# A change to a kernel

A Trainium2 kernel in raw Bass. Each change is traced through the code before it is run; then its result is given, and at the end why.

## The inputs

From the reference program:

~~~python
D_MODEL = 1024
BATCH = 1
SEQ = 512
DEPTH = 2
DEC_BATCH = 8
DEC_SEQ = 8
PAST_LEN = 2048
PAGE_SIZE = 128
HEAD_DIM = 64
MIX_WIDTH = D_MODEL
NSA_HEADS = 8
NSA_KV_HEADS = 2
NSA_GROUP = NSA_HEADS // NSA_KV_HEADS
NSA_WIDTH = NSA_HEADS * HEAD_DIM
KV_W = NSA_KV_HEADS * HEAD_DIM
CONV_CH = MIX_WIDTH - NSA_WIDTH
N_BRANCH = 3
CMP_BLOCK = 32
CMP_STRIDE = 16
CMP_HIDDEN = 128
SEL_BLOCK = 64
N_SELECT = 16
WINDOW = 512
CONV_WIDTH = 31
D_FF = 2816
FFN_CONV_WIDTH = 3
ROPE_THETA = 10000.0
EPS = 1e-6
Q_BLOCK = 128
GATE_COLS = NSA_HEADS * N_BRANCH
IN_COLS = NSA_WIDTH + 6 * KV_W + GATE_COLS + 2 * CONV_CH
kernel_name = "hymba_nsa_conformer_convffn_step"
~~~

The reference program's inputs, by name, type and shape:

~~~text
x_prompt: float32 [1, 512, 1024]
x_sample: float32 [8, 8, 1024]
cache_k_cmp: float32 [2, 160, 128, 2, 64]
cache_v_cmp: float32 [2, 160, 128, 2, 64]
cache_k_slc: float32 [2, 160, 128, 2, 64]
cache_v_slc: float32 [2, 160, 128, 2, 64]
state_k_win: float32 [2, 8, 512, 2, 64]
state_v_win: float32 [2, 8, 512, 2, 64]
state_conv: float32 [2, 8, 30, 512]
state_ffn_conv: float32 [2, 8, 2, 2816]
page_table: int32 [8, 16]
attn_norm: float32 [2, 1024]
w_in: float32 [2, 1024, 2328]
q_norm: float32 [2, 64]
k_norm: float32 [2, 3, 64]
kc_norm: float32 [2, 64]
cmp_pos: float32 [2, 32, 64]
cmp_w1_k: float32 [2, 2048, 128]
cmp_w2_k: float32 [2, 128, 64]
cmp_w1_v: float32 [2, 2048, 128]
cmp_w2_v: float32 [2, 128, 64]
conv_w: float32 [2, 31, 512]
conv_b: float32 [2, 512]
conv_ln_g: float32 [2, 512]
conv_ln_b: float32 [2, 512]
w_out: float32 [2, 1024, 1024]
ffn_norm: float32 [2, 1024]
w_up: float32 [2, 1024, 5632]
ffn_conv_w: float32 [2, 3, 2816]
ffn_conv_b: float32 [2, 2816]
w_down: float32 [2, 2816, 1024]
~~~

## The kernel

This version passes the check below. Parts that the changes do not touch are left out, as marked.

~~~python
from collections import defaultdict
from contextlib import ExitStack
import concourse.bass as bass
import numpy as np
from concourse import mybir
F32 = mybir.dt.float32
BF16 = mybir.dt.bfloat16
I32 = mybir.dt.int32
U32 = mybir.dt.uint32
ALU = mybir.AluOpType
ACT = mybir.ActivationFunctionType
X = mybir.AxisListType.X
ds = bass.ds
P = 128
DM, SEQ, DEPTH, DB, DS, PAST, PAGE = 1024, 512, 2, 8, 8, 2048, 128
HD, NH, NKV, G = 64, 8, 2, 4
CC = 512
DFF = 2816
WIN, CW, FW = 512, 31, 3
# ... lines 20 to 24 left out
NS = DB * DS
NT = SEQ + NS
HN = NT // 2
KD = DM // P
CT = CC // P
FT = DFF // P
# ... lines 31 to 42 left out
XSEG = CW - 1 + DS
XS0 = CW - 1 + SEQ
XW = XS0 + DB * XSEG
FSEG = FW - 1 + DS
FS0 = FW - 1 + SEQ
FWD = FS0 + DB * FSEG
FO_W = FWD - (FW - 1)
# ... lines 50 to 88 left out
def host_layouts(a):
# ... lines 90 to 98 left out
    w_up = a["w_up"].reshape(DEPTH, KD, P, 2, FT, P).transpose(0, 4, 3, 2, 1, 5)
# ... lines 100 to 113 left out
    hist = np.zeros((DEPTH, P, CT, DB, XSEG), f)
# ... lines 115 to 126 left out
def build(nc, I, O):
    ctx = ExitStack()
    with ctx:
# ... lines 130 to 132 left out
        catT = sb("catT", [P, KD, NT])
        XC = sb("XC", [P, CT, XW])
        WR = sb("WR", [P, 4, KD, P])
        rA = sb("rA", [P, KD * NT])
        rB = sb("rB", [P, 2 * FT * P])
        rC = sb("rC", [P, FT * NT])
        rD = sb("rD", [P, 8192])
# ... lines 140 to 167 left out
        ps = ctx.enter_context(nc.psum_tensor("ps", [P, 8, 512], F32))
        PV, FP = par[:, PV0:FP0], par[:, FP0:GN0]
        Gn, kcg, w2 = par[:, GN0:KG0], par[:, KG0:W20], par[:, W20:PARW]
        hT = rA[:, :].rearrange("p (k n) -> p k n", k=KD)
        WD = rB[:, :].rearrange("p (s n) -> p s n", s=2)
        Z = rC[:, 0:5 * QKVC].rearrange("p (t c) -> p t c", t=5)
        o = 5 * QKVC
        QT = rC[:, o:o + G * NT].rearrange("p (g n) -> p g n", g=G)
        o += G * NT
        KT = rC[:, o:o + 2 * NT].rearrange("p (b n) -> p b n", b=2)
        o += 2 * NT
# ... lines 179 to 187 left out
        DG = rD[:, 0:CW * P]
        kvc = [rD[:, 0:4096], rC[:, 0:4096]]
        actT = rC[:, :].rearrange("p (f n) -> p f n", f=FT)
        lowf = catT[0:64, 0:2, :].rearrange("p k n -> p (k n)")[:, 0:NCAND * NCAND]
# ... lines 192 to 196 left out
        S = rA[0:64, 0:2704]
        KwT = [rA[:, 2704:3216], XC[:, 0, CW - 1:XS0]]
        vwin = [rA[:, 3216:3728], XC[:, 1, CW - 1:XS0]]
        VN = [rA[0:DS, 3728:3984], XC[0:DS, 2, CW - 1:CW - 1 + 2 * P]]
        ksT, vsl = rB[:, 0:2048], rB[:, 2048:4096]
        PTS = rB[:, 4096:4096 + 23 * 64].rearrange("p (k n) -> p k n", k=23)
        w1 = [rD[:, 4096 + 2048 * i:6144 + 2048 * i].rearrange("p (j m) -> p j m", j=16) for i in range(2)]
        sq2 = [rD[:, 576 * i:576 * (i + 1)] for i in range(2)]
        nrs = rD[:, 1152:1728]
        gth = [rD[:, 2304 + 576 * i:2880 + 576 * i] for i in range(2)]
        GBf = [rD[:, 594 * i:594 * (i + 1)] for i in range(2)]
# ... lines 208 to 223 stand in the diff
            seen_of = defaultdict(int)
            def count(name, k=1):
                seen_of[name] += k
                return sh[name], seen_of[name]
            return seen_of, count
        def halves(ap):
            return ap.rearrange("p (a n) -> p a n", a=2)
        def flat(ap):
            return ap.rearrange("p a n -> p (a n)")
        block = ctx.enter_context(nc.Block())
        @block.sync
        def _(sp):
            seen_of, count = counter()
            def ring(s, src):
                seen_of["unit_made"] += 1
# ... lines 239 to 244 stand in the diff
                return [sp.value_load(pgs[0:1, b * 16 + g:b * 16 + g + 1], min_val=0, max_val=NPOOL - 1) for g in range(16)]
            def fetch_cmp(l, b, at):
                for g, page in enumerate(at):
                    sp.dma_start(kvc[b % 2][:, 256 * g:256 * (g + 1)],
                                 I["kvc"][l, ds(page, 1)].rearrange("a p e -> (a p) e")).then_inc(sh["kv_in"], 16)
            def fetch_window(l, b):
                q = b % 2
                sp.dma_start(KwT[q], I["kwT"][l, b]).then_inc(sh[f"win_in{q}"], 16)
                sp.dma_start(vwin[q], I["state_v_win"][l, b].rearrange("(p j) h d -> p (j h d)", j=4)).then_inc(sh[f"win_in{q}"], 16)
                sp.dma_start(VN[q][:, 0:P], O["s_v_slc"][l, b].rearrange("s h d -> s (h d)")).then_inc(sh[f"win_in{q}"], 16)
                sp.dma_start(VN[q][:, P:2 * P], O["s_v_win"][l, b, WIN - DS:WIN].rearrange("s h d -> s (h d)")).then_inc(sh[f"win_in{q}"], 16)
            def fetch_keys(l, b, at):
                for g, page in enumerate(at):
                    sp.dma_start(ksT[:, P * g:P * (g + 1)],
                                 I["ksT"][l, ds(page, 1)].rearrange("a p e -> (a p) e")).then_inc(sh["ks_in"], 16)
            def down(l, m):
                sp.dma_start(WD[:, m % 2], I["w_down"][l, m]).then_inc(sh[f"wd_in{m % 2}"], 16)
            for i in range(4):
                sp.dma_start(xT[:, 2 * i:2 * i + 2, :], I["x"][:, 2 * i:2 * i + 2, :]).then_inc(sh[f"x_in{i}"], 16)
            sp.dma_start(pgs[:, :], I["page_table"].rearrange("b m -> (b m)").rearrange("(a n) -> a n", a=1)).then_inc(sh["pages_in"], 16)
            for l in range(DEPTH):
                for s in range(4):
                    ring(s, I["w_glu"][l, s])
                if l:
                    sp.wait_ge(*count("down_made", KD))
# ... lines 270 to 273 left out
                sp.dma_start(rD[:, 4096:8192], I["w1"][l]).then_inc(sh["w1_in"], 16)
                for s in range(4):
                    ring(s, I["w_glu"][l, 4 + s])
                for ch in range(2, NCH):
                    sp.wait_ge(*count("z_made", 5))
                    qkv(l, ch)
                sp.wait_ge(*count("z_made", 10))
                sp.wait_ge(*count("glu_done", CT))
                sp.dma_start(O["uc"][l], XC[:, :, SEQ:XW]).then_inc(sh["uc_out"], 16)
                for s in range(4):
                    ring(s, I["w_out"][l, s])
                sp.wait_ge(sh["pages_in"], 16)
                sp.wait_ge(*count("pe_conv_made"))
                first = pages(0)
                fetch_cmp(l, 0, first)
                fetch_keys(l, 0, first)
                sp.wait_ge(*count("conv_made", CT - 1))
                sp.wait_ge(*count("uc_out", 16))
                if l + 1 < DEPTH:
                    sp.dma_start(XC[:, :, XS0:XW], I["hist"][l + 1].rearrange("p (c n) -> p c n", c=CT)).then_inc(sh["hist_in"], 16)
# ... lines 294 to 300 left out
                for b in range(DB):
                    if b:
                        sp.wait_ge(*count("pv_done"))
                    if b + 1 < DB:
                        fetch_window(l, b + 1)
                        sp.wait_ge(*count("slc_made"))
                        fetch_keys(l, b + 1, later)
                    if b + 2 < DB:
                        later = pages(b + 2)
                        sp.wait_ge(*count("hid_made", 2))
                        fetch_cmp(l, b + 2, later)
# ... lines 312 to 323 stand in the diff
                for m in range(2, KD):
                    sp.wait_ge(sh["down_made"], l * KD + m - 1)
                    down(l, m)
            for k in range(KD):
                sp.wait_ge(sh["x_upd"], (DEPTH * 2 - 1) * KD + k + 1)
                sp.dma_start(O["y"][:, k, :], xT[:, k, :]).then_inc(sh["y_out"], 16)
            sp.wait_ge(sh["y_out"], 16 * KD)
        @block.gpsimd
        def _(pool):
            seen_of, count = counter()
            pool.memset(ones[:, :], 1.0).then_inc(sh["const_ok"], 1)
            pool.memset(nhalf[:, :], -0.5).then_inc(sh["const_ok"], 1)
            pool.memset(flat(QB[:, :, :]), 0.0).then_inc(sh["const_ok"], 1)
            pool.memset(XC[:, :, 0:CW - 1], 0.0).then_inc(sh["const_ok"], 1)
# ... lines 338 to 344 left out
            def gather_values(l, b):
                gather(vsl, I["cache_v_slc"].rearrange("l n (c j) h d -> (l n c) (j h d)", j=CHUNK), chunks(l, b), "vs_in")
# ... lines 347 to 350 left out
            def layer(l):
# ... lines 352 to 355 left out
                pool.wait_ge(*count("z_made", 20))
# ... lines 357 to 372 left out
                if l == 0:
                    for d, s in (("s_k_win", "state_k_win"), ("s_v_win", "state_v_win")):
                        pool.dma_start(O[d].rearrange("l b w h d -> (l b) (w h d)")[:, 0:(WIN - DS) * P],
                                       I[s].rearrange("l b w h d -> (l b) (w h d)")[:, DS * P:WIN * P]).then_inc(sh["bulk_out"], 16)
# ... lines 377 to 382 left out
                pool.wait_ge(*count("h_made", 2 * KD))
# ... lines 384 to 386 left out
                for f in range(FT):
                    pool.wait_ge(*count("gb_ready"))
                    gb = GBf[f % 2]
                    pool.tensor_copy(FS[:, f, 0:2], gb[:, FS0 - 2:FS0])
                    pool.tensor_copy(FS[:, f, 2:18].rearrange("p (b n) -> p b n", b=DB),
                                     gb[:, FS0:FWD].rearrange("p (b n) -> p b n", b=DB)[:, :, FSEG - 2:FSEG]).then_inc(sh["fs_saved"], 1)
                pool.wait_ge(sh["fs_saved"], (l + 1) * FT)
                pool.dma_start(O["ff"][l], flat(FS)).then_inc(sh["ff_out"], 16)
# ... lines 395 to 400 left out
        def _(pe):
            mm, tr = pe.matmul, pe.transpose
            seen_of, count = counter()
            pe.wait_ge(sh["const_ok"], 4)
            def square_sum(k, bank, bufs, n):
                pe.wait_ge(*count("sq_made"))
                for hf in range(2):
                    ins = mm(ps[:, bank + hf, 0:HN], ones[:, :], bufs[k % 2][:, hf * HN:(hf + 1) * HN], start=k == 0, stop=k == n - 1)
                ins.then_inc(sh["sq_summed"], 1)
# ... lines 410 to 417 left out
            def ring_unit(n, rhs, bank, each=None):
                pe.wait_ge(*count(f"wr_in{n % 4}", 16))
                return unit(flat(WR[:, n % 4]), rhs, bank, each=each)
            def glu(l):
                for n in range(2 * CT):
                    if n % 2 == 0 and n >= 4:
                        pe.wait_ge(*count("glu_done"))
                    ring_unit(n, hT, 2 * (n % 4), "h_made" if n == 0 else None).then_inc(sh["unit_made"], 1)
                pe.wait_ge(*count("glu_done", 2))
            def project(l):
                for ch in range(NCH):
                    pe.wait_ge(*count(f"wd_in{ch % 2}", 16))
                    for t, m in TT:
                        if ch:
                            pe.wait_ge(*count("z_kept"))
# ... lines 433 to 435 left out
                        ins.then_inc(sh["z_made"], 1)
# ... lines 437 to 441 left out
                pe.wait_ge(*count("z_kept", 5))
            def convolve(l):
# ... lines 444 to 450 left out
                for c in range(CT):
                    pe.wait_ge(*count("conv_made" if c < CT - 1 else "pe_conv_kept"))
                    for hf in range(2):
                        ins = mm(ps[:, 5 + hf, 0:HN], ones[:, :], catT[:, CT + c, hf * HN:(hf + 1) * HN], start=c == 0, stop=c == CT - 1)
                ins.then_inc(sh["mu_made"], 1)
# ... lines 456 to 481 left out
            def keys_T(nb, bank):
                pe.wait_ge(*count("kn_made"))
                tr(ps[:, bank, 384:384 + nb], KN[0:nb, :], ident[0:nb, 0:nb]).then_inc(sh["kct_made"], 1)
# ... lines 485 to 513 left out
            def prompt(l):
                def scores(u):
# ... lines 516 to 523 left out
                    mm(ps[:, 4, 64 * (u % 2):64 * (u % 2) + NCP], q, KcT[2][hp, 0:NCP], start=True, stop=True).then_inc(sh["sc_made"], 1)
                def turn_p(u):
# ... lines 526 to 528 left out
                    for e, (o, cnt) in enumerate(((0, t + 1), (512, t + 1), (1024, 1))):
                        seen_of["pt_kept"] += 1
                        if seen_of["pt_kept"] > 2:
                            pe.wait_ge(sh["pt_kept"], seen_of["pt_kept"] - 2)
# ... lines 533 to 536 left out
                def weigh(u, base):
# ... lines 538 to 541 left out
                    if seen_of["o_kept"] > 1:
                        pe.wait_ge(sh["o_kept"], seen_of["o_kept"] - 1)
# ... lines 544 to 547 left out
                    mm(out, Vc[2][0:NCP, :], pt[0:NCP, 8, :], start=False, stop=True).then_inc(sh["o_made"], 1)
# ... lines 549 to 559 left out
                pe.wait_ge(sh["o_kept"], seen_of["o_kept"])
            def decode(l):
# ... lines 562 to 566 left out
                for b in range(DB):
# ... lines 568 to 574 left out
                    mm(rows[:, 7, 0:DS], QB[:, b, :], KT[:, 0, new], start=True, stop=True)
                    mm(rows[:, 7, DS:2 * DS], QB[:, b, :], KT[:, 1, new], start=True, stop=True)
                    mm(rows[:, 5, 16:16 + NCS], QB[:, b, :], KcT[b % 2][:, 0:NCS], start=True, stop=True).then_inc(sh["small_made"], 1)
                    pe.wait_ge(*count(f"win_in{b % 2}", 64))
                    mm(rows[:, 6, :], QB[:, b, :], KwT[b % 2], start=True, stop=True).then_inc(sh["win_made"], 1)
                    selected(b, 2)
                    seen_of["s_kept"] += 1
                    if seen_of["s_kept"] > 1:
                        pe.wait_ge(sh["s_kept"], seen_of["s_kept"] - 1)
                    selected(b, 3).then_inc(sh["slc_made"], 1)
                    pe.wait_ge(*count("pc_ready"))
                    mm(ps[0:NCS, 5, 256:320], S[:, 2576:2576 + NCS], grp[:, :], start=True, stop=True).then_inc(sh["pct_made"], 1)
                    pe.wait_ge(*count("pct_kept"))
                    mm(rows[:, 5, 320:320 + NCAND], PcT[0:NCS, :], ov[0:NCS, :], start=True, stop=True).then_inc(sh["imp_made"], 1)
# ... lines 589 to 591 left out
                    pe.wait_ge(*count("s_ready"))
                    for e in range(3):
# ... lines 594 to 599 left out
                        ins.then_inc(sh["st_made"], 1)
                    if b + 1 < DB:
                        sample_second(0)
                    pe.wait_ge(*count("st_kept", 3))
                    pe.wait_ge(*count("vs_in", 16))
                    out = ps[:, 3, 0:64]
                    for j in range(16):
                        mm(out, vsl[:, j * P:(j + 1) * P], PTS[:, j, :], start=j == 0, stop=False)
                    for j in range(4):
                        mm(out, vwin[b % 2][:, j * P:(j + 1) * P], PTS[:, 16 + j, :], start=False, stop=False)
                    for n in range(2):
                        mm(out, VN[b % 2][:, n * P:(n + 1) * P], PTS[0:DS, 20 + n, :], start=False, stop=False)
                    mm(out, Vc[b % 2][0:NCS, :], PTS[0:NCS, 22, :], start=False, stop=True).then_inc(sh["pv_done"], 1)
                    if b + 1 < DB:
                        sample_second(1)
                        keys_T(NCS, 4)
                pe.wait_ge(sh["s_kept"], seen_of["s_kept"])
                pe.wait_ge(*count("conv_done", 4))
            def mix(l):
                for n in range(KD):
                    if n >= 3:
                        pe.wait_ge(*count("x_upd"))
                    ring_unit(n, catT, 2 * (n % 3)).then_inc(sh["unit_made"], 1)
                    if n:
                        square_sum(n - 1, 6, sq2, KD)
# ... lines 625 to 635 stand in the diff
                for m in range(KD):
                    pe.wait_ge(*count(f"wd_in{m % 2}", 16))
                    if m >= 2:
                        pe.wait_ge(*count("x_upd"))
                    if m == 0:
                        for f in range(FT):
                            pe.wait_ge(*count("act_done"))
                            for hf in range(2):
                                ins = mm(ps[:, hf, 0:HN], WD[:, 0, f * P:(f + 1) * P], actT[:, f, hf * HN:(hf + 1) * HN],
                                         start=f == 0, stop=f == FT - 1)
                    else:
                        ins = unit(WD[:, m % 2], actT, 2 * (m % 2), FT)
                    ins.then_inc(sh["down_made"], 1)
# ... lines 649 to 652 left out
                pe.wait_ge(*count("x_upd", 2))
# ... lines 654 to 677 left out
        def _(act):
            seen_of, count = counter()
            def copy(out, in_):
                return act.activation(out, in_, ACT.Copy)
            act.dma_start(par[:, :], I["par"][0]).then_inc(sh["par_in"], 16)
            act.dma_start(XC[:, :, XS0:XW], I["hist"][0].rearrange("p (c n) -> p c n", c=CT)).then_inc(sh["hist_in"], 16)
            for dst, name in ((ident, "c_ident"), (rope, "c_rope"), (causal, "c_causal"), (cmpm, "c_cmpm"),
                              (seen, "c_seen"), (winm, "c_winm"), (newm, "c_newm"), (ov, "c_ov"), (sub, "c_sub"), (grp, "c_grp")):
                act.dma_start(dst[:, :], I[name]).then_inc(sh["const_in"], 16)
            act.dma_start(lowf, I["c_lower"]).then_inc(sh["const_in"], 16)
            act.dma_start(pgi[:, :], I["chunk_pages"]).then_inc(sh["const_in"], 16)
            def square(k, buf, src):
                if k >= 2:
                    act.wait_ge(*count("sq_summed"))
                act.activation(buf[k % 2], src, ACT.Square).then_inc(sh["sq_made"], 1)
# ... lines 693 to 695 left out
            def glu(l):
                for c in range(CT):
                    act.wait_ge(*count("unit_made", 2))
                    if c >= 2:
                        act.wait_ge(*count("glu_done"))
                    b0 = 4 * (c % 2) + 2
                    act.activation(halves(gth[c % 2]), ps[:, b0:b0 + 2, 0:HN], ACT.Tanh, scale=0.5).then_inc(sh["glu_gate"], 1)
# ... lines 703 to 711 left out
            def middle(l):
                for ch in range(NCH):
                    for t, m in TT:
                        act.wait_ge(*count("z_made"))
                        copy(Z[0:m, t, ch * CHW:(ch + 1) * CHW], ps[0:m, t, 0:CHW]).then_inc(sh["z_kept"], 1)
                act.wait_ge(*count("posb_made"))
                copy(posb[:, :], ps[:, 7, 0:2]).then_inc(sh["posb_kept"], 1)
                act.wait_ge(*count("z_kept", 20))
# ... lines 720 to 726 left out
                act.activation(catT[:, KD - 1, SEQ:NT], ps[:, 1, 0:NS], ACT.Identity, bias=PV[:, wcol + CW:wcol + CW + 1]).then_inc(sh["pe_conv_kept"], 1)
# ... lines 728 to 731 left out
                act.wait_ge(*count("sq_summed", 2))
# ... lines 733 to 736 left out
                for t, m in TT:
                    act.wait_ge(*count("tr_made"))
                    copy(QT[:, :, t * P:t * P + m], ps[:, (2 * t) % 4, 0:G * m].rearrange("p (g n) -> p g n", g=G)).then_inc(sh["tr_kept"], 1)
                    act.wait_ge(*count("tr_made"))
                    copy(KT[:, :, t * P:t * P + m], ps[:, (2 * t + 1) % 4, 0:2 * m].rearrange("p (g n) -> p g n", g=2)).then_inc(sh["tr_kept"], 1)
# ... lines 742 to 755 left out
            def values_kept(nb, to):
                act.wait_ge(*count("cmp_out"))
                copy(to[0:nb, :], ps[0:nb, 7, 256:384]).then_inc(sh["vct_kept"], 1)
            def keys_kept(nb, to):
                act.wait_ge(*count("kct_made"))
                copy(to[:, 0:nb], ps[:, 4, 384:384 + nb]).then_inc(sh["kct_kept"], 1)
# ... lines 762 to 767 left out
            def prompt(l):
# ... lines 769 to 777 left out
                def turned_p(u):
                    t = u % 4
                    for e, (o, cnt, w) in enumerate(((0, t + 1, P), (4, t + 1, P), (8, 1, NCP))):
                        act.wait_ge(*count("pt_made"))
                        copy(PT[u % 2][0:w, o:o + cnt, :],
                             ps[0:w, 6 + (3 * u + e) % 2, 0:cnt * P].rearrange("p (k n) -> p k n", n=P)).then_inc(sh["pt_kept"], 1)
                def out_kept(u):
                    g, h, t = u // 8, u // 4 % 2, u % 4
                    act.wait_ge(*count("o_made"))
                    hp = slice(HD * h, HD * (h + 1))
                    copy(catT[hp, g, t * P:(t + 1) * P], ps[hp, 5, (u % 2) * P:(u % 2 + 1) * P]).then_inc(sh["o_kept"], 1)
# ... lines 789 to 798 left out
                for c in range(CT):
# ... lines 800 to 802 left out
                    act.activation(thl[c % 2], catT[:, CT + c, :], ACT.Tanh, scale=0.5).then_inc(sh["ln_tanh"], 1)
                act.wait_ge(*count("conv_done", 2))
            def decode(l):
                for b in range(DB):
# ... lines 807 to 809 left out
                    act.wait_ge(*count("w_masked"))
                    act.activation(S[:, 2056:2576], S[:, 2056:2576], ACT.Exp, bias=st[0:64, 15:16], scale=SCALE, accum_out=st[0:64, 17:18])
                    act.wait_ge(*count("pct_made"))
                    copy(PcT[0:NCS, :], ps[0:NCS, 5, 256:320]).then_inc(sh["pct_kept"], 1)
                    act.wait_ge(*count("s_masked"))
                    act.activation(S[:, 0:2056], S[:, 0:2056], ACT.Exp, bias=st[0:64, 14:15], scale=SCALE, accum_out=st[0:64, 16:17]).then_inc(sh["s_exped"], 1)
                    if b + 1 < DB:
                        tanhed(0, NCS)
                    for e in range(3):
                        act.wait_ge(*count("st_made"))
                        if e < 2:
                            copy(PTS[:, 8 * e:8 * e + 8, :], ps[:, e, :].rearrange("p (k n) -> p k n", n=64)).then_inc(sh["st_kept"], 1)
                        else:
                            copy(PTS[:, 16:20, :], ps[:, 2, 0:256].rearrange("p (k n) -> p k n", n=64))
                            copy(PTS[0:DS, 20:22, :], ps[0:DS, 2, 256:384].rearrange("p (k n) -> p k n", n=64))
                            copy(PTS[0:NCS, 22, :], ps[0:NCS, 2, 384:448]).then_inc(sh["st_kept"], 1)
                    if b + 1 < DB:
                        tanhed(1, NCS)
                        keys_squared(NCS)
                    act.wait_ge(*count("pv_done"))
                    for h in range(2):
                        hp = slice(HD * h, HD * (h + 1))
                        ins = copy(catT[hp, 0:G, SEQ + b * DS:SEQ + (b + 1) * DS], ps[hp, 3, h * 32:(h + 1) * 32].rearrange("p (g i) -> p g i", g=G))
                    ins.then_inc(sh["s_kept"], 1)
                    if b + 1 < DB:
                        values_kept(NCS, Vc[(b + 1) % 2])
                        keys_kept(NCS, KcT[(b + 1) % 2])
# ... lines 837 to 861 stand in the diff
                    ready(k)
                    square(k, sq2, xT[:, k, :])
                act.wait_ge(*count("sq_summed", 2))
                root(nrs)
            def x_loaded(k):
                if k % 2 == 0:
                    act.wait_ge(*count(f"x_in{k // 2}", 16))
            def x_updated(k):
                act.wait_ge(*count("x_upd"))
            squares(x_loaded)
# ... lines 872 to 883 left out
        def _(dve):
            tt, ts, stt = dve.tensor_tensor, dve.tensor_scalar, dve.scalar_tensor_tensor
            seen_of, count = counter()
            def step(ins):
                ins.then_inc(sh["dve_step"], 1)
                dve.wait_ge(*count("dve_step"))
            def setup():
                dve.wait_ge(sh["const_in"], 16 * 12)
                dve.wait_ge(sh["const_ok"], 4)
                ts(idx[:, 0:DB], pgi[:, :], float(PAGE // CHUNK), sub[:, 0:1], ALU.mult, ALU.add).then_inc(sh["setup"], 1)
                dve.memset(MX[:, P:P + 32], 0.0).then_inc(sh["idx_made"], 1)
                dve.tensor_copy(lower[:, :], lowf).then_inc(sh["idx_made"], 1)
                dve.wait_ge(sh["setup"], 1)
                ts(idx[:, DB:2 * DB], idx[:, 0:DB], float(NPOOL * PAGE // CHUNK), None, ALU.add).then_inc(sh["idx_made"], 1)
            def rstd(bank, width, out):
                ts(halves(out), ps[:, bank:bank + 2, 0:HN], 1.0 / width, EPS, ALU.mult, ALU.add).then_inc(sh["var_made"], 1)
                dve.wait_ge(*count("std_made"))
                step(dve.reciprocal(out, out))
            def norm(which):
                dve.wait_ge(*count("sq_summed", KD))
# ... lines 904 to 909 stand in the diff
                    dve.wait_ge(*count("glu_gate"))
                    q = c % 2
                    step(ts(gth[q], gth[q], 0.5, 0.5, ALU.mult, ALU.add))
                    xc = XC[:, c, :]
                    b0 = 4 * q
                    tt(xc[:, CW - 1:CW - 1 + HN], gth[q][:, 0:HN], ps[:, b0, 0:HN], ALU.mult)
                    tt(xc[:, CW - 1 + HN:XS0], gth[q][:, HN:SEQ], ps[:, b0 + 1, 0:SEQ - HN], ALU.mult)
                    tt(xc[:, XS0:XW].rearrange("p (b n) -> p b n", b=DB)[:, :, CW - 1:XSEG],
                       gth[q][:, SEQ:NT].rearrange("p (b n) -> p b n", b=DB),
                       ps[:, b0 + 1, SEQ - HN:HN].rearrange("p (b n) -> p b n", b=DB), ALU.mult).then_inc(sh["glu_done"], 1)
            def convolve(l):
                dve.wait_ge(*count("glu_done", CT))
                for c in range(CT - 1):
                    xc, yc = XC[:, c, :], catT[:, CT + c, :]
                    xs = xc[:, XS0:XW].rearrange("p (b n) -> p b n", b=DB)
                    ys = yc[:, SEQ:NT].rearrange("p (b n) -> p b n", b=DB)
                    for k in range(CW):
                        w = PV[:, 16 + 34 * c + k:17 + 34 * c + k]
                        if k == 0:
                            bias = PV[:, 16 + 34 * c + CW:17 + 34 * c + CW]
                            ts(yc[:, 0:SEQ], xc[:, 0:SEQ], w, bias, ALU.mult, ALU.add)
                            ins = ts(ys, xs[:, :, 0:DS], w, bias, ALU.mult, ALU.add)
                        else:
                            stt(yc[:, 0:SEQ], xc[:, k:k + SEQ], w, yc[:, 0:SEQ], ALU.mult, ALU.add)
                            ins = stt(ys, xs[:, :, k:k + DS], w, ys, ALU.mult, ALU.add)
                        if k < CW - 1:
                            step(ins)
                    ins.then_inc(sh["conv_made"], 1)
            def head_means(t):
# ... lines 939 to 941 left out
                step(dve.tensor_reduce(ms, SQ[t % 2][0:m, :].rearrange("p (h d) -> p h d", h=14), X, ALU.add))
                ts(ms, ms, 1.0 / HD, EPS, ALU.mult, ALU.add).then_inc(sh["head_ms"], 1)
            def heads(t):
# ... lines 945 to 947 left out
                step(ts(gates, gates, 0.5, 0.5, ALU.mult, ALU.add))
# ... lines 949 to 959 left out
                tt(yq, zq, rq, ALU.mult)
                step(tt(yk, zk, rk, ALU.mult))
                tt(yq, yq, Gn[0:m, 0:HD].unsqueeze(1).to_broadcast([m, 8, HD]), ALU.mult)
                step(tt(yk, yk, Gn[0:m, HD:4 * HD].rearrange("p (j d) -> p j d", j=3).unsqueeze(2).to_broadcast([m, 3, 2, HD]), ALU.mult))
# ... lines 964 to 977 left out
            def heads_and_ln(l):
# ... lines 979 to 983 left out
                dve.wait_ge(*count("mu_made"))
                step(ts(halves(lnmu), ps[:, 5:7, 0:HN], 1.0 / CC, None, ALU.mult))
                for c in range(CT):
                    tt(catT[:, CT + c, :], catT[:, CT + c, :], lnmu, ALU.subtract).then_inc(sh["mu_taken"], 1)
                head_means(3)
                heads(2)
                dve.wait_ge(*count("sq_summed", CT))
# ... lines 991 to 994 left out
                for c in range(CT):
                    y = catT[:, CT + c, :]
                    step(tt(y, y, lnrs, ALU.mult))
                    ts(y, y, PV[:, 16 + 34 * c + 32:16 + 34 * c + 33], PV[:, 16 + 34 * c + 33:16 + 34 * c + 34], ALU.mult, ALU.add).then_inc(sh["ln_made"], 1)
            def gelu_in(n, nb):
# ... lines 1000 to 1003 left out
                stt(g, g, 1.0, x, ALU.add, ALU.mult).then_inc(sh["cmp_in"], 1)
                dve.wait_ge(*count("cmp_in"))
                ts(x, x, 0.5, None, ALU.mult).then_inc(sh["cmp_half"], 1)
            def gelu_out(n, nb):
# ... lines 1008 to 1010 left out
                stt(g, g, 1.0, x, ALU.add, ALU.mult).then_inc(sh["cmp_g"], 1)
            def key_norm(nb):
# ... lines 1013 to 1015 left out
                ts(KM[0:nb, 0:2], KM[0:nb, 0:2], 1.0 / HD, EPS, ALU.mult, ALU.add).then_inc(sh["kn_ms"], 1)
                dve.wait_ge(*count("kn_rs"))
                step(tt(kn, ps[0:nb, 4, 256:384].rearrange("p (h d) -> p h d", h=2), KM[0:nb, 2:4].unsqueeze(2).to_broadcast([nb, 2, HD]), ALU.mult))
                tt(kn, kn, kcg[0:nb, :].unsqueeze(1).to_broadcast([nb, 2, HD]), ALU.mult).then_inc(sh["kn_made"], 1)
# ... lines 1020 to 1025 left out
            def prompt(l):
                def mask(u):
# ... lines 1028 to 1030 left out
                    if seen_of["pt_made"] > 6:
                        dve.wait_ge(sh["pt_made"], seen_of["pt_made"] - 6)
# ... lines 1033 to 1057 left out
                for c in range(CT):
# ... lines 1059 to 1061 left out
                    tt(y, y, thl[c % 2], ALU.mult).then_inc(sh["conv_done"], 1)
            def decode(l):
                s = st[0:64]
                sc = S[:, 2576:2576 + NCS]
                if l:
                    dve.wait_ge(sh["s_kept"], l * DB)
                dve.wait_ge(*count("tr_kept", 10))
                for h in range(2):
                    hp = slice(HD * h, HD * (h + 1))
                    for g in range(G):
                        ins = dve.tensor_copy(QB[hp, :, 32 * h + 8 * g:32 * h + 8 * g + 8],
                                              QT[hp, g, SEQ:NT].rearrange("p (b i) -> p b i", b=DB))
                ins.then_inc(sh["qb_made"], 1)
                dve.wait_ge(*count("gates_in", 128))
                for b in range(DB):
                    dve.wait_ge(*count("small_made"))
                    step(dve.tensor_reduce(s[:, 0:1], ps[0:64, 5, 16:16 + NCS], X, ALU.max))
                    ts(s[:, 1:2], s[:, 0:1], -SCALE, None, ALU.mult).then_inc(sh["cmp_max"], 1)
                    dve.wait_ge(*count("win_made"))
                    for o, w, src, m, c in ((2048, DS, ps[0:64, 7, 0:DS], newm, 8), (2056, WIN, ps[0:64, 6, :], winm, 9),
                                            (2568, DS, ps[0:64, 7, DS:2 * DS], newm, 10)):
                        ins = dve.tensor_tensor_reduce(S[:, o:o + w], src, m[:, :], 1.0, -3.0e38, ALU.add, ALU.max, s[:, c:c + 1])
                    step(ins)
                    step(dve.tensor_reduce(s[:, 13:14], s[:, 9:11], X, ALU.max))
                    ts(s[:, 15:16], s[:, 13:14], -SCALE, None, ALU.mult).then_inc(sh["w_masked"], 1)
                    dve.wait_ge(*count("cmp_exp"))
                    step(ts(s[:, 3:4], s[:, 2:3], 1e-30, None, ALU.max))
                    step(dve.reciprocal(s[:, 3:4], s[:, 3:4]))
                    ts(sc, sc, s[:, 3:4], None, ALU.mult).then_inc(sh["pc_ready"], 1)
                    dve.wait_ge(*count("imp_made"))
                    step(dve.tensor_copy(impv[:, 0:NCAND], ps[0:64, 5, 320:320 + NCAND]))
# ... lines 1093 to 1097 left out
                    tt(gt, vj, vi, ALU.is_gt)
                    step(tt(eq, vj, vi, ALU.is_equal))
                    step(tt(S[:, 900:1800], S[:, 900:1800], lower[:, :], ALU.mult))
                    step(tt(S[:, 0:900], S[:, 0:900], S[:, 900:1800], ALU.add))
                    step(dve.tensor_reduce(impv[:, NCAND:2 * NCAND], gt, X, ALU.add))
                    step(ts(MX[:, P + 1:P + 1 + NCAND], impv[:, NCAND:2 * NCAND], NPICK - 0.5, NEG, ALU.is_gt, ALU.mult))
                    step(dve.tensor_copy(MX[:, 0:P].rearrange("p (n e) -> p n e", e=4), MX[:, P:P + 32].unsqueeze(2).to_broadcast([64, 32, 4])))
                    dve.wait_ge(*count("slc_made"))
                    for n in range(4):
                        ins = dve.tensor_tensor_reduce(S[:, n * 512:(n + 1) * 512].rearrange("p (j n) -> p j n", j=4),
                                                       ps[0:64, n, :].rearrange("p (j n) -> p j n", j=4),
                                                       MX[:, 0:P].unsqueeze(1).to_broadcast([64, 4, P]),
                                                       1.0, -3.0e38, ALU.add, ALU.max, s[:, 4 + n:5 + n])
                    step(ins)
                    step(dve.tensor_reduce(s[:, 12:13], s[:, 4:9], X, ALU.max))
                    ts(s[:, 14:15], s[:, 12:13], -SCALE, None, ALU.mult).then_inc(sh["s_masked"], 1)
# ... lines 1114 to 1116 left out
                    dve.wait_ge(*count("s_exped"))
                    step(ts(s[:, 16:18], s[:, 16:18], 1e-30, None, ALU.max))
                    step(dve.reciprocal(s[:, 16:18], s[:, 16:18]))
                    step(tt(s[:, 16:18], s[:, 16:18], GR[:, b * 3 + 1:b * 3 + 3], ALU.mult))
                    ts(S[:, 0:2056], S[:, 0:2056], s[:, 16:17], None, ALU.mult)
                    ts(S[:, 2056:2576], S[:, 2056:2576], s[:, 17:18], None, ALU.mult).then_inc(sh["s_ready"], 1)
                    if b + 1 < DB:
                        gelu_out(0, NCS)
                        gelu_in(1, NCS)
                        gelu_out(1, NCS)
# ... lines 1127 to 1150 stand in the diff
                    stt(af[:, SEQ:NT].rearrange("p (b n) -> p b n", b=DB), seg, 0.5,
                        up[:, SEQ:NT].rearrange("p (b n) -> p b n", b=DB), ALU.mult, ALU.mult).then_inc(sh["act_done"], 1)
            def contract(l):
                for m in range(KD):
                    dve.wait_ge(*count("down_made"))
                    xm = halves(xT[:, m, :])
                    b0 = 2 * (m % 2)
                    tt(xm, xm, ps[:, b0:b0 + 2, 0:HN], ALU.add).then_inc(sh["x_upd"], 1)
            setup()
            for l in range(DEPTH):
                dve.wait_ge(*count("par_in", 16))
                norm(0)
                glu(l)
                convolve(l)
                heads_and_ln(l)
                dve.wait_ge(*count("posb_kept"))
                compress(NCP)
                compress(NCS)
# ... lines 1169 to 1175 stand in the diff
OUTS = [("y", (P, KD, NT)), ("p_k_cmp", PK), ("p_v_cmp", PK), ("p_k_slc", PK),
        ("p_v_slc", PK), ("p_k_win", PK), ("p_v_win", PK), ("uc", (DEPTH, P, CT, XW - SEQ)), ("ff", (DEPTH, P, FT * 18)),
        ("s_k_cmp", SK), ("s_v_cmp", SK), ("s_k_slc", SK), ("s_v_slc", SK),
        ("s_k_win", SW), ("s_v_win", SW)]
def kernel(**inputs):
    from concourse.bacc import Bacc
    from concourse.bass_utils import run_bass_kernel_spmd
    nc = Bacc("TRN2", target_bir_lowering=False, num_devices=1)
    arrays, I, O = {}, {}, {}
    laid = host_layouts({n: np.asarray(a) for n, a in inputs.items()})
    laid["chunk_pages"] = np.repeat(laid["page_table"], PAGE // CHUNK, 1).T
    for name, a in list(host_tables().items()) + list(laid.items()):
        a = np.ascontiguousarray(a)
        arrays["in_" + name] = a
        I[name] = nc.dram_tensor("in_" + name, a.shape, mybir.dt.from_np(a.dtype), kind="ExternalInput").ap()
    for name, shape in OUTS:
        O[name] = nc.dram_tensor("out_" + name, shape, F32, kind="ExternalOutput").ap()
    build(nc, I, O)
    r = run_bass_kernel_spmd(nc, [arrays], core_ids=[0])
    o = {name: r.results[0]["out_" + name] for name, _ in OUTS}
    y = o["y"].transpose(2, 1, 0).reshape(NT, DM)
    uc = o["uc"].transpose(0, 3, 2, 1).reshape(DEPTH, XW - SEQ, CC)
    ff = o["ff"].reshape(DEPTH, P, FT, 18).transpose(0, 3, 2, 1).reshape(DEPTH, 18, DFF)
    p_conv = uc[:, None, 0:CW - 1]
    s_conv = uc[:, CW - 1:].reshape(DEPTH, DB, XSEG, CC)[:, :, DS:]
    return (y[None, 0:SEQ], y[SEQ:].reshape(DB, DS, DM),
            *[o["p_" + n] for n in ("k_cmp", "v_cmp", "k_slc", "v_slc", "k_win", "v_win")], p_conv, ff[:, None, 0:2],
            *[o["s_" + n] for n in ("k_cmp", "v_cmp", "k_slc", "v_slc", "k_win", "v_win")], s_conv,
            ff[:, 2:].reshape(DEPTH, DB, FW - 1, DFF))
~~~

## The check

Each version is built for the chip and then run in the instruction-level simulator with its race detector on. The run must end, and the outputs must be finite and agree with the reference within bounds. A version can fail by a data race, a semaphore race, a deadlock, NaN or inf, wrong values, a read of memory that it has not written, or a refusal by the build. The simulator fills memory that was never written with NaN and refuses most reads of bytes that still belong to an earlier tile.

## Change 1, to the kernel above

~~~diff
--- before.py
+++ after.py
@@ -208,16 +208,23 @@
         gcf = [rD[:, 1188 + 594 * i:1782 + 594 * i] for i in range(2)]
         thf = [rD[:, 2376 + 594 * i:2970 + 594 * i] for i in range(2)]
         upf = [rD[:, 3564 + 576 * i:4140 + 576 * i] for i in range(2)]
+        UH = [rD[:, 7160 + HN * i:7160 + HN * (i + 1)] for i in range(2)]
+        UV = rD[:, 7736:7736 + HN]
+        WS = [XC[:, :, CW - 1:XS0].rearrange("p s (k n) -> p s k n", k=4),
+              rD[:, 5112:7160].rearrange("p (s k n) -> p s k n", s=4, k=4)]
+        S4 = [WS[0][:, 3], WS[1][:, 3], rB[:, FT * P:FT * P + 512].rearrange("p (k n) -> p k n", k=4)]
+        HS = catT[:, :, :].rearrange("p k n -> p (k n)").rearrange("p (s k n) -> p s k n", s=4, k=4)
+        ring6 = [WR[:, i] for i in range(4)] + [rB[:, 2 * FT * P - KD * P * (2 - i):2 * FT * P - KD * P * (1 - i)].rearrange("p (k n) -> p k n", k=KD) for i in range(2)]
         FS = rD[:, 4716:4716 + FT * 18].rearrange("p (f n) -> p f n", f=FT)
         gates_dram = nc.dram_tensor("gates_scratch", (NS, 24), F32, kind="Internal").ap()
         names = ("x_in0 x_in1 x_in2 x_in3 const_in pages_in const_ok idx_made setup par_in hist_in w1_in uc_out "
-                 "wr_in0 wr_in1 wr_in2 wr_in3 wd_in0 wd_in1 unit_made z_made z_kept down_made sq_made sq_summed mu_made "
+                 "wr_in0 wr_in1 wr_in2 wr_in3 wr_in4 wr_in5 wd_in0 wd_in1 unit_made z_made z_kept down_made sq_made sq_summed mu_made "
                  "var_made std_made h_made glu_gate glu_done conv_made diag_made pe_conv_made pe_conv_kept mu_taken "
                  "ln_made ln_tanh conv_done head_sq head_ms head_rs qk_done kv_out gates_out gates_in tr_made tr_kept "
                  "posb_made posb_kept kv_in xt_tr xt_cp hid_made cmp_in cmp_half cmp_th cmp_g cmp_out kn_sq kn_ms kn_rs kn_made "
                  "kct_made kct_kept vct_kept sc_made masked exped p_ready pt_made pt_kept o_made o_kept ks_in vs_in "
                  "win_in0 win_in1 pv_done qb_made small_made slc_made win_made cmp_max cmp_exp pc_ready pct_made pct_kept "
-                 "imp_made w_masked s_masked s_exped s_ready st_made st_kept s_kept x_upd ff_kept gb_ready gc_done "
+                 "imp_made w_masked s_masked s_exped s_ready st_made st_kept s_kept x_upd t_made ws_made p1_made p1_kept first_made u_made last_made g1_ready c_taken gb_ready gc_done "
                  "fs_saved ff_tanh act_done gb_zero ff_out y_out bulk_out dve_step").split()
         sh = {n: ctx.enter_context(nc.semaphore(n)) for n in names}
         def counter():
@@ -239,6 +246,12 @@
                 if seen_of["unit_made"] > 4:
                     sp.wait_ge(sh["unit_made"], seen_of["unit_made"] - 4)
                 sp.dma_start(flat(WR[:, s]), src).then_inc(sh[f"wr_in{s}"], 16)
+            def up_ring(l, n):
+                s = (n + 4) % 6
+                seen_of["unit_made"] += 1
+                if n >= 2:
+                    sp.wait_ge(sh["unit_made"], seen_of["unit_made"] - 6)
+                sp.dma_start(flat(ring6[s]), I["w_up"][l, n]).then_inc(sh[f"wr_in{s}"], 16)
             def qkv(l, ch):
                 sp.dma_start(WD[:, ch % 2, 0:KD * CHW], I["w_qkv"][l, ch]).then_inc(sh[f"wd_in{ch % 2}"], 16)
             def pages(b):
@@ -312,12 +325,13 @@
                 sp.wait_ge(*count("slc_made"))
                 sp.wait_ge(*count("hid_made", 2))
                 sp.wait_ge(*count("pv_done"))
-                for m in range(2):
-                    down(l, m)
+                down(l, 0)
                 for s in range(4):
                     ring(s, I["w_out"][l, 4 + s])
                 for n in range(2 * FT):
-                    ring(n % 4, I["w_up"][l, n])
+                    up_ring(l, n)
+                sp.wait_ge(sh["unit_made"], seen_of["unit_made"])
+                down(l, 1)
                 if l + 1 < DEPTH:
                     sp.wait_ge(*count("act_done", FT))
                     sp.dma_start(par[:, :], I["par"][l + 1]).then_inc(sh["par_in"], 16)
@@ -625,11 +639,52 @@
                 square_sum(KD - 1, 6, sq2, KD)
                 pe.wait_ge(*count("x_upd", 3))
             def expand(l):
-                for n in range(2 * FT):
-                    if n >= 4:
-                        pe.wait_ge(*count("ff_kept"))
-                    ring_unit(n, hT, 2 * (n % 4), "h_made" if n == 0 else None).then_inc(sh["unit_made"], 1)
-                pe.wait_ge(*count("ff_kept", 4))
+                def product(bank, w, h):
+                    for k in range(4):
+                        ins = mm(ps[:, bank, 0:HN], w[:, k, :], h[:, k, :], start=k == 0, stop=k == 3)
+                    return ins
+                def units(f):
+                    return ring6[(2 * f + 4) % 6], ring6[(2 * f + 5) % 6]
+                left, right = slice(0, HN), slice(HN, NT)
+                def first(f):
+                    wg, wu = units(f)
+                    for s in ((2 * f + 4) % 6, (2 * f + 5) % 6):
+                        pe.wait_ge(*count(f"wr_in{s}", 16))
+                    if f >= 2:
+                        pe.wait_ge(*count("p1_kept"))
+                    if f == 0:
+                        pe.wait_ge(*count("h_made", 4))
+                    product(7 * (f % 2), wg[:, 0:4], hT[:, 0:4, left]).then_inc(sh["p1_made"], 1)
+                    pe.wait_ge(*count("ws_made"))
+                    if f == 0:
+                        pe.wait_ge(*count("t_made"))
+                    else:
+                        pe.wait_ge(*count("u_made"))
+                    product(2, WS[f % 2][:, 0], HS[:, 0])
+                    if f == 0:
+                        pe.wait_ge(*count("t_made"))
+                    product(3, WS[f % 2][:, 2], HS[:, 2])
+                    if f == 0:
+                        pe.wait_ge(*count("t_made"))
+                    product(1, WS[f % 2][:, 1], HS[:, 1]).then_inc(sh["first_made"], 1)
+                def rest(f):
+                    wg, wu = units(f)
+                    if f:
+                        pe.wait_ge(*count("c_taken"))
+                    product(4, wg[:, 4:8], hT[:, 4:8, left])
+                    product(5, S4[f % 3], hT[:, 4:8, right])
+                    if f == 0:
+                        pe.wait_ge(*count("t_made"))
+                        pe.wait_ge(*count("h_made", 4))
+                    product(6, wu[:, 4:8], HS[:, 3]).then_inc(sh["unit_made"], 2)
+                first(0)
+                for f in range(FT):
+                    if f + 1 < FT:
+                        first(f + 1)
+                    rest(f)
+                pe.wait_ge(*count("p1_kept", 2))
+                pe.wait_ge(*count("u_made"))
+                pe.wait_ge(*count("c_taken"))
                 pe.wait_ge(*count("fs_saved", FT))
             def contract(l):
                 last = l == DEPTH - 1
@@ -837,25 +892,20 @@
             def expand(l):
                 act.wait_ge(*count("gb_zero"))
                 act.wait_ge(*count("unit_made", KD))
+                def kept(f):
+                    act.wait_ge(*count("p1_made"))
+                    if f >= 2:
+                        act.wait_ge(*count("act_done"))
+                    copy(UH[f % 2], ps[:, 7 * (f % 2), 0:HN]).then_inc(sh["p1_kept"], 1)
+                    seg = GBf[f % 2][:, FS0:FWD].rearrange("p (b n) -> p b n", b=DB)
+                    copy(seg[:, :, 0:FW - 1], FP[:, f * 20 + 4:f * 20 + 20].rearrange("p (b n) -> p b n", b=DB)).then_inc(sh["g1_ready"], 1)
+                kept(0)
                 for f in range(FT):
-                    act.wait_ge(*count("unit_made"))
-                    if f >= 2:
-                        act.wait_ge(*count("fs_saved"))
-                        act.wait_ge(*count("act_done"))
-                    gb, b0 = GBf[f % 2], 4 * (f % 2)
-                    copy(gb[:, FW - 1:FW - 1 + HN], ps[:, b0, 0:HN])
-                    copy(gb[:, FW - 1 + HN:FS0], ps[:, b0 + 1, 0:SEQ - HN])
-                    seg = gb[:, FS0:FWD].rearrange("p (b n) -> p b n", b=DB)
-                    hist = FP[:, f * 20 + 4:f * 20 + 20].rearrange("p (b n) -> p b n", b=DB)
-                    copy(seg[:, :, 0:FW - 1], hist)
-                    copy(seg[:, :, FW - 1:FSEG], ps[:, b0 + 1, SEQ - HN:HN].rearrange("p (b n) -> p b n", b=DB)).then_inc(sh["gb_ready"], 1)
-                    act.wait_ge(*count("gb_ready"))
-                    act.sem_inc(sh["ff_kept"], 1)
-                    act.wait_ge(*count("unit_made"))
-                    copy(halves(upf[f % 2]), ps[:, b0 + 2:b0 + 4, 0:HN]).then_inc(sh["ff_kept"], 1)
+                    if f + 1 < FT:
+                        kept(f + 1)
                     act.wait_ge(*count("gc_done"))
                     act.activation(thf[f % 2][:, 0:FO_W], gcf[f % 2][:, 0:FO_W], ACT.Tanh, scale=0.5).then_inc(sh["ff_tanh"], 1)
-                act.wait_ge(*count("fs_saved", 2))
+                seen_of["unit_made"] += 2 * FT
                 act.wait_ge(*count("act_done", 2))
             def squares(ready):
                 for k in range(KD):
@@ -904,6 +954,7 @@
                 rstd(6, DM, nrs)
                 for k in range(KD):
                     stt(hT[:, k, :], xT[:, k, :], PV[:, 8 * which + k:8 * which + k + 1], nrs, ALU.mult, ALU.mult).then_inc(sh["h_made"], 1)
+                count("h_made", KD)
             def glu(l):
                 dve.wait_ge(*count("hist_in", 16))
                 for c in range(CT):
@@ -1127,24 +1178,74 @@
                         key_norm(NCS)
             def mix(l):
                 dve.wait_ge(*count("unit_made", 2 * CT))
+                for s in range(4):
+                    count(f"wr_in{s}", 16 * (2 * CT + KD) // 4)
                 for n in range(KD):
                     dve.wait_ge(*count("unit_made"))
                     xm = halves(xT[:, n, :])
                     b0 = 2 * (n % 3)
                     tt(xm, xm, ps[:, b0:b0 + 2, 0:HN], ALU.add).then_inc(sh["x_upd"], 1)
+            def weight_sums(f):
+                wg, wu = ring6[(2 * f + 4) % 6], ring6[(2 * f + 5) % 6]
+                w = WS[f % 2]
+                if f >= 2:
+                    dve.wait_ge(sh["first_made"], seen_of["first_made"] - 1)
+                for s in ((2 * f + 4) % 6, (2 * f + 5) % 6):
+                    dve.wait_ge(*count(f"wr_in{s}", 16))
+                step(tt(w[:, 0], wu[:, 0:4], wu[:, 4:8], ALU.add))
+                tt(w[:, 2], wg[:, 0:4], wu[:, 0:4], ALU.subtract)
+                step(tt(w[:, 1], w[:, 0], wg[:, 0:4], ALU.subtract))
+                tt(S4[f % 3], wg[:, 4:8], w[:, 1], ALU.subtract).then_inc(sh["ws_made"], 1)
+            def input_sums():
+                a11, a21 = hT[:, 0:4, 0:HN], hT[:, 4:8, 0:HN]
+                a12, a22 = hT[:, 0:4, HN:NT], hT[:, 4:8, HN:NT]
+                dve.wait_ge(sh["h_made"], seen_of["h_made"])
+                tt(HS[:, 0], a12, a11, ALU.subtract).then_inc(sh["t_made"], 1)
+                tt(HS[:, 2], a22, a12, ALU.subtract).then_inc(sh["t_made"], 1)
+                dve.wait_ge(*count("t_made", 2))
+                tt(HS[:, 1], a22, HS[:, 0], ALU.subtract).then_inc(sh["t_made"], 1)
+                dve.wait_ge(*count("t_made"))
+                tt(HS[:, 3], a21, HS[:, 1], ALU.subtract).then_inc(sh["t_made"], 1)
+                count("t_made")
+            def combine(f):
+                q = f % 2
+                up, gb = upf[q], GBf[q]
+                dve.wait_ge(*count("p1_kept"))
+                dve.wait_ge(*count("first_made"))
+                step(tt(UV, UH[q], ps[:, 1, 0:HN], ALU.add))
+                if f >= 2:
+                    dve.wait_ge(*count("fs_saved"))
+                tt(gb[:, FW - 1 + HN:FS0], UV[:, 0:SEQ - HN], ps[:, 2, 0:SEQ - HN], ALU.add)
+                tt(gb[:, FS0:FWD].rearrange("p (b n) -> p b n", b=DB)[:, :, FW - 1:FSEG],
+                   UV[:, SEQ - HN:HN].rearrange("p (b n) -> p b n", b=DB),
+                   ps[:, 2, SEQ - HN:HN].rearrange("p (b n) -> p b n", b=DB), ALU.add)
+                step(tt(up[:, 0:HN], UV, ps[:, 3, 0:HN], ALU.add))
+                tt(up[:, HN:NT], up[:, 0:HN], ps[:, 2, 0:HN], ALU.add).then_inc(sh["u_made"], 1)
             def expand(l):
-                seen_of["unit_made"] += 2 * FT
+                combine(0)
                 for f in range(FT):
+                    q = f % 2
+                    gb = GBf[q]
+                    if f + 1 < FT:
+                        combine(f + 1)
+                    if f + 2 < FT:
+                        weight_sums(f + 2)
+                    dve.wait_ge(*count("unit_made", 2))
+                    seg = gb[:, FS0:FWD].rearrange("p (b n) -> p b n", b=DB)[:, :, FW - 1:FSEG]
+                    tt(upf[q][:, 0:HN], upf[q][:, 0:HN], ps[:, 6, 0:HN], ALU.add)
+                    tt(gb[:, FW - 1:FW - 1 + HN], UH[q], ps[:, 4, 0:HN], ALU.add)
+                    tt(gb[:, FW - 1 + HN:FS0], gb[:, FW - 1 + HN:FS0], ps[:, 5, 0:SEQ - HN], ALU.add)
+                    tt(seg, seg, ps[:, 5, SEQ - HN:HN].rearrange("p (b n) -> p b n", b=DB), ALU.add).then_inc(sh["gb_ready"], 1)
                     dve.wait_ge(*count("gb_ready"))
-                    q = f % 2
-                    gb, gc, th, up = GBf[q], gcf[q][:, 0:FO_W], thf[q][:, 0:FO_W], upf[q]
+                    dve.sem_inc(sh["c_taken"], 1)
+                    dve.wait_ge(*count("g1_ready"))
+                    gc, th, up = gcf[q][:, 0:FO_W], thf[q][:, 0:FO_W], upf[q]
                     w = [FP[:, f * 20 + k:f * 20 + k + 1] for k in range(4)]
                     step(ts(gc, gb[:, 0:FO_W], w[0], w[3], ALU.mult, ALU.add))
                     step(stt(gc, gb[:, 1:1 + FO_W], w[1], gc, ALU.mult, ALU.add))
                     stt(gc, gb[:, 2:2 + FO_W], w[2], gc, ALU.mult, ALU.add).then_inc(sh["gc_done"], 1)
                     dve.wait_ge(*count("ff_tanh"))
                     step(stt(th, th, 1.0, gc, ALU.add, ALU.mult))
-                    dve.wait_ge(*count("ff_kept", 2))
                     af = actT[:, f, :]
                     stt(af[:, 0:SEQ], th[:, 0:SEQ], 0.5, up[:, 0:SEQ], ALU.mult, ALU.mult)
                     seg = thf[q][:, FS0:FWD].rearrange("p (b n) -> p b n", b=DB)[:, :, 0:DS]
@@ -1169,7 +1270,10 @@
                 prompt(l)
                 decode(l)
                 mix(l)
+                weight_sums(0)
+                weight_sums(1)
                 norm(1)
+                input_sums()
                 expand(l)
                 contract(l)
 PK, SK, SW = (DEPTH, 1, SEQ, NKV, HD), (DEPTH, DB, DS, NKV, HD), (DEPTH, DB, WIN, NKV, HD)
~~~

### Trace

1. The hunks, in order.
 - Buffers: `UH` is rD 7160:7736, `UV` is 7736:8024, `WS[0]` is XC columns 30:542, and `WS[1]` is rD 5112:7160. `S4` gets a third slot at rB 2816:3328. `HS` lies over catT, and `ring6` adds rB 3584:5632. New semaphores replace `ff_kept`.
 - sync: `up_ring` has six slots, and `down(l, 1)` moves after all up units.
 - PE `expand`: seven products per f, in bank 0 or 7, then 2, 3, 1, then 4, 5, 6.
 - ScalarE `expand`: `kept` fills `UH` and the history columns; its `fs_saved` waits go.
 - DVE: `count("h_made", KD)`, the `wr_in` counts, `weight_sums`, `input_sums`, `combine`, and a new `expand`.
 - Layer loop: `weight_sums(0)`, `weight_sums(1)` and `input_sums()` around `norm(1)`.

2. Is the algebra right? The weight sums are S1 = A21+A22, S3 = A11-A21, S2 = S1-A11 and S4 = A12-S2. `HS` holds T1 = B12-B11, T3 = B22-B12, T2 = B22-T1, and B21-T2. `UV` = P1+P6. Gate right is `UV`+bank 2+bank 5. Up left is `UV`+bank 3+bank 6, where bank 6 already carries the minus sign. Up right is `UV`+bank 3+bank 2. Gate left is P1+bank 4. This is the Winograd form, and the fp32 values are sound.

3. Do the buffers overlap? GBf, gcf, thf and upf end at 4716 and FS ends at 4716+396 = 5112. `WS[1]` ends at 7160, `UH` at 7736, and `UV` at 8024 of 8192. In rB, slot 4 is 3584:4608, slot 5 is 4608:5632, and `S4[2]` ends at 3328. `down(l, 0)` writes 0:2816 only. The vsl and PTS bytes under the slots are free, since sync has counted eight `pv_done` by then. XC's window copies end with the same `pv_done`. catT is free once DVE has seen all mix units. No overlap remains.

4. Do the ring waits protect the slots? Layer 0 has 16 units before the up phase. n=2 uses slot 0 and waits 19-6 = 13, which is the w_out unit last in WR[0]. n=5 waits 16. n=6 uses slot 4 and waits 17, met by the +2 of `rest(0)`. A slot is also read by DVE, but PE waits `ws_made` in `first(f)` before `rest(f)` raises `unit_made`. After n=43 sync waits 60, so `down(l, 1)` may overwrite `S4[2]` and both slots. DVE's `wr_in` base is 16*16//4 = 64 per WR slot, which equals the four loads of each before the up phase. No early refill and no cycle.

5. Are the PSUM banks kept apart? `first(f)` from f=2 waits `p1_kept` f-1, so the copy from the same bank 0 or 7 has ended. From f=1 it waits `u_made`, raised after DVE's last read of banks 1 to 3. `rest(f)` waits `c_taken`, raised after DVE's own wait on `gb_ready`. In layer totals `p1_kept` is 20+2, `u_made` 21+1, and `c_taken` 21+1. All are 22, so layer 1 starts in step. Each DVE op has one PSUM input, as the Trainium skill's PSUM page demands.

6. Does `rest(0)` read hT 4:8 before its `h_made` wait? The quoted order is `product(4, ...)`, `product(5, ...)`, then the wait. `first(0)` has already waited three `t_made`, and DVE raised those only after `dve.wait_ge(sh["h_made"], seen_of["h_made"])`. That line closes it.

7. Are DVE's own dependencies waited for? The Trainium skill's VectorE page warns that the DRAIN does not make a same-engine read after write safe. `UV`, up left, S1 and S2 each go through `step`. The unstepped writes of gate right are followed by a stepped up-left op before they are read in `expand`. `gb_ready` is waited before the convolution. `WS[f % 2]` is rewritten after `first_made` for f-2, and the three `S4` slots after `unit_made` for f-3. These hold.

8. Are `UH` and the history columns reused safely? `kept(f)` for f>=2 waits `act_done` f-1, so DVE iteration f-2 is over. Its per-layer count is 20+2 = 22. GpSimd reads gb 512:514 and segment columns 8:10, while `kept` writes columns 0:2, so those bytes are disjoint. The history copy also runs beside DVE's columns 2:10, again disjoint, and `g1_ready` precedes the convolution.

9. Who now orders DVE's gb writes after GpSimd's reads? GpSimd runs `pool.tensor_copy(FS[:, f, 0:2], gb[:, FS0 - 2:FS0])` and the segment copy, raising `fs_saved` 22 times per layer. The removed ScalarE code waited once for each f>=2 and then ran `act.wait_ge(*count("fs_saved", 2))`: 22 per layer. The new guard in `combine` is `if f >= 2: dve.wait_ge(*count("fs_saved"))`: 20 per layer. No closing count of 2 appears in the new DVE `expand` or in the printed `contract` and layer loop.

10. Layer 0 by hand: `combine(2)` waits 1, which is the save of f=0 in GBf[0]. `combine(21)` waits 20, the save of f=19 in GBf[1]. Correct. DVE's count ends at 20, the semaphore at 22.

11. Layer 1: `combine(2)` waits 21, but the semaphore already stands at 22. It must be 23 for the save of f=0. `combine(3)` waits 22, also already true, while 24 is needed. A middle trip, f=10, waits 29 and needs 31. The last, f=21, waits 40 and needs 42. Every wait is two saves short, so DVE may write gb 290:514 and segment columns 2:10 while GpSimd has not read 512:514 and columns 8:10 of f-2.

12. Does another path supply the order? Inside the loop DVE waits on `p1_kept`, `first_made`, `wr_in`, `unit_made`, `g1_ready` and `ff_tanh`, from ScalarE, PE and sync. ScalarE's loop no longer waits on GpSimd. PE waits `fs_saved` only after its last `rest`, and sync waits nothing from GpSimd there. `gb_ready` goes the other way. The Trainium skill's overview says engines run in parallel and synchronise only through semaphores, so program position gives nothing. The write after read is unordered in layer 1.

13. Ranking: the waits can all be satisfied, so nothing hangs, and the values are probably right because the GpSimd copies are short. The missing order exists on every schedule of layer 1, first at `combine(2)` against the save of f=0. A lost closing count of two `fs_saved` leaves the gb rewrite racing GpSimd's read. The forecast is a data race in SBUF on GBf. The remaining doubt is a left-out DVE line that would advance that count.

Verdict before the run: it fails with a data race (chance of passing: 8 in 100).

### Result

The version failed with a data race.

~~~text
RaceCondition: Single-core race (core 0)
WRITE(rD) without proper synchronization with prior op READ(rD) which is Pool instruction #147, but this WRITE is only synchronized with Pool instructions through #146.
Prior Instruction I-6118 :  PL TensorCopy wait:S[gb_ready]>=23 out=[dt.float32@rD_set+4716:[[8192, 128], [1, 2]]] in=[dt.float32@rD_set+512:[[8192, 128], [1, 2]]] 
Current Instruction I-19488 : DVE TensorTensor wait:S[fs_saved]>=21 out=[dt.float32@rD_set+290:[[8192, 128], [1, 224]]] in=[dt.float32@rD_set+7736:[[8192, 128], [1, 224]], dt.float32@ps_set+1024:[[4096, 128], [1, 224]]] op=AluOpType.add 
  Fil
~~~

## Trying a fix

Step 11 found this fault. The write to rD 290 is `combine(2)`'s gate-right op in layer 1, released at `fs_saved` 21; the unsynchronised read at rD 512 is Pool's f=0 save, after `gb_ready` 23. Pool #146 precedes that read, #147. DVE lacks the closing count of 2.

~~~diff
--- before.py
+++ after.py
@@ -1252,4 +1252,5 @@
                     stt(af[:, SEQ:NT].rearrange("p (b n) -> p b n", b=DB), seg, 0.5,
                         up[:, SEQ:NT].rearrange("p (b n) -> p b n", b=DB), ALU.mult, ALU.mult).then_inc(sh["act_done"], 1)
+                dve.wait_ge(*count("fs_saved", 2))
             def contract(l):
                 for m in range(KD):
~~~

DVE now counts 20+2 = 22 saves per layer, so layer 1's `combine(2)` waits 23 and `combine(21)` waits 42, each the save of f-2. The closing wait of 22 cannot block: Pool's last save needs only `gb_ready`, already raised. The other new counters balance over a layer. A later fault in layer 1 could still be hidden behind the first, but its buffer reuse has the same waits as layer 0, which got past the detector. Chance of passing: 88 in 100.

The patched version passed the check.

The pass confirms that the closing count of two restores the order in layer 1; the patched version was not run on a chip. The patch cures the fault. The closing wait adds no order before DVE's `contract`, since PE already waits `pe.wait_ge(*count("fs_saved", FT))` before the products whose `down_made` DVE awaits. Nothing of the change is given up. A bare `count("fs_saved", 2)` there would carry the same base into layer 1.

## Why change 1 failed

The deciding rule, that engines synchronise only through semaphores, is the Trainium skill's (its overview). Before the change ScalarE wrote `gb` after its own `fs_saved` waits, and its closing wait for two carried the full 22 into the next layer. On a chip the same write could overtake a late Pool read and corrupt the saved state; how often that would happen was not measured.

The trace in hindsight. The forecast was right, for the right cause. Steps 9 to 11 decided it, and their arithmetic holds.

Step 12's list covers the waits on other engines besides `fs_saved`; DVE's waits on its own `gb_ready` and `dve_step` bring no order from GpSimd, so its conclusion stands.

The doubt in step 13, a left-out DVE line advancing the count, is settled by the printed wait. The pass of the patched version supports steps 2 to 8 in the simulator only. "values are probably right" remains not run.

To carry over. When a guard on a semaphore that accumulates across layers moves to another engine, check that each wait there still names the increment that it needs in later layers. Where the target comes from a running count, the new engine's count must advance per layer by as much as the producer raises the semaphore, including any closing count in the deleted code.
